# A change to a kernel

A Trainium2 kernel in Tile for eight cores. Each change is traced through the code before it is run; then its result is given, and at the end why.

## The inputs

From the reference program:

~~~python
D_MODEL = 1024
BATCH = 1
SEQ = 256
DEPTH = 1
N_MEM = 256
EPS = 1e-6
GLA_HEADS = 4
GLA_DK = D_MODEL // 16
GLA_DV = D_MODEL // 8
GLA_RANK = 16
GLA_GATE_NORMALIZER = 16.0
GLA_CHUNK = 64
MOBA_HEADS = 4
MOBA_DH = D_MODEL // 16
MOBA_BLOCK = 256
MOBA_TOPK = 3
MOBA_QBLOCK = 128
MEM_HEADS = 4
MEM_DH = D_MODEL // 16
GLA_QK_W = GLA_HEADS * GLA_DK
GLA_V_W = GLA_HEADS * GLA_DV
MOBA_W = MOBA_HEADS * MOBA_DH
MEM_W = MEM_HEADS * MEM_DH
D_MIX = GLA_V_W + MOBA_W + MEM_W
IN_SPLITS = (GLA_QK_W, GLA_QK_W, GLA_V_W, GLA_V_W, GLA_RANK, MOBA_W, MOBA_W, MOBA_W, MEM_W)
D_IN = sum(IN_SPLITS)
N_GROUPS = 4
EXPERTS_PER_GROUP = 8
N_EXPERTS = N_GROUPS * EXPERTS_PER_GROUP
MOE_TOPK = 2
MOE_FF = D_MODEL // 2
MOE_BLOCK = 128
kernel_name = 'hymba_gla_moba_mem_hmoe_layer'
_drawn_inputs = setup_float32
def setup_float32(seed: int = 0) -> dict:
    key = jax.random.key(0)
    ks = jax.random.split(key, 24)
    L = DEPTH
    def nrm(k, shape, fan_in):
        return jax.random.normal(k, shape, jnp.float32) * fan_in ** -0.5
    def gain(k, shape):
        return 1.0 + 0.02 * jax.random.normal(k, shape, jnp.float32)
    return {
        'x': jax.random.normal(ks[0], (BATCH, SEQ, D_MODEL), jnp.float32),
        'mem': jax.random.normal(ks[1], (BATCH, N_MEM, D_MODEL), jnp.float32),
        'attn_norm_g': gain(ks[2], (L, D_MODEL)),
        'mem_norm_g': gain(ks[3], (L, D_MODEL)),
        'w_in': nrm(ks[4], (L, D_MODEL, D_IN), D_MODEL),
        'w_gla_gk': nrm(ks[5], (L, GLA_RANK, GLA_QK_W), GLA_RANK),
        'b_gla_gk': 0.1 * jax.random.normal(ks[6], (L, GLA_QK_W), jnp.float32),
        'gla_out_norm_g': gain(ks[7], (L, GLA_DV)),
        'moba_q_norm_g': gain(ks[8], (L, MOBA_DH)),
        'moba_k_norm_g': gain(ks[9], (L, MOBA_DH)),
        'w_mem_kv': nrm(ks[10], (L, D_MODEL, 2 * MEM_W), D_MODEL),
        'mem_q_norm_g': gain(ks[11], (L, MEM_DH)),
        'mem_k_norm_g': gain(ks[12], (L, MEM_DH)),
        'w_out': nrm(ks[13], (L, D_MIX, D_MODEL), D_MIX),
        'ffn_norm_g': gain(ks[14], (L, D_MODEL)),
        'w_router_group': nrm(ks[15], (L, D_MODEL, N_GROUPS), D_MODEL),
        'b_router_group': 0.01 * jax.random.normal(ks[16], (L, N_GROUPS), jnp.float32),
        'w_router_expert': nrm(ks[17], (L, N_GROUPS, D_MODEL, EXPERTS_PER_GROUP), D_MODEL),
        'b_router_expert': 0.01 * jax.random.normal(ks[18], (L, N_GROUPS, EXPERTS_PER_GROUP), jnp.float32),
        'w_gate': nrm(ks[19], (L, N_EXPERTS, D_MODEL, MOE_FF), D_MODEL),
        'w_up': nrm(ks[20], (L, N_EXPERTS, D_MODEL, MOE_FF), D_MODEL),
        'w_down': nrm(ks[21], (L, N_EXPERTS, MOE_FF, D_MODEL), MOE_FF),
    }
def setup_float32(seed=0):
    import zlib
    import numpy as np
    out = dict(_drawn_inputs(seed))
    spreads = {}
    factors = {'mem_norm_g': 8.0,
     'gla_out_norm_g': 25.131,
     'moba_q_norm_g': 29.929,
     'moba_k_norm_g': 29.432,
     'mem_q_norm_g': 8.0,
     'mem_k_norm_g': 8.0,
     'b_router_group': 62.178,
     'b_router_expert': 25.006,
     'b_gla_gk': 2.903,
     'ffn_norm_g': 8.0}
    for name, (base, spread) in spreads.items():
        noise = np.random.default_rng([zlib.crc32(name.encode()), seed]).standard_normal(out[name].shape)
        drawn = base * np.exp(spread * noise) if base else spread * noise
        out[name] = jnp.asarray(drawn.astype(out[name].dtype))
    for name, factor in factors.items():
        out[name] = (out[name] * factor).astype(out[name].dtype)
    return out
def setup_inputs():
    return {k: jnp.asarray(v).astype(jnp.bfloat16) for k, v in setup_float32(0).items()}
~~~

## The kernel

This version passes the check below. Parts that the changes do not touch are left out, as marked.

~~~python
import numpy as np
import concourse.bass as bass
from concourse import mybir
F32 = mybir.dt.float32
BF = mybir.dt.bfloat16
U8 = mybir.dt.uint8
ALU = mybir.AluOpType
ACT = mybir.ActivationFunctionType
AX = mybir.AxisListType
EPS = 1e-6
NEG = -1.0e30
G8 = [list(range(8))]
CAP = 32
CAP = 32
ORDERED = {mybir.EngineType.PE, mybir.EngineType.Activation, mybir.EngineType.DVE, mybir.EngineType.Pool}
CAP = 32
def input_shard_spec():
    ax = ("core_a", "core_b", "hbm")
    return {
        "w_gate": (None, ax),
        "w_up": (None, ax),
        "w_down": (None, ax),
    }
def kernel(tc, ins, outs):
    nc = tc.nc
    V, S, P, T = nc.vector, nc.scalar, nc.gpsimd, nc.tensor
# ... lines 27 to 29 left out
    NS = mybir.DependencyInfo(mybir.DependencyClass.NoSync, mybir.DependencyReason.DATA)
    SY = mybir.DependencyInfo(mybir.DependencyClass.Sync, mybir.DependencyReason.DATA)
    def behind(later, earlier):
        tc.add_manual_dep(later.ins, earlier.ins.name, NS, reason="order")
    with tc.sbuf_pool(name="sb", bufs=1) as sb, tc.psum_pool(name="pp", bufs=8) as pp:
        def ps(shape, dt=F32, name="ps"):
            return pp.tile(shape, dt, name=name, tag="bank")
        cur = [sb]
        def st(shape, dt, name):
            return cur[0].tile(shape, dt, name=name, tag=name)
        def flat(a):
            return a.rearrange("p a b -> p (a b)")
        pro = tc.manual_schedule(engines=ORDERED)
# ... lines 43 to 45 left out
        S.dma_start(out=x_sb[:, 0], in_=ins["x"][0, 0:128])
# ... lines 47 to 82 left out
        ident = st([128, 128], F32, "ident")
        P.memset(ident[:], 0.0)
        P.affine_select(out=ident[:], in_=ident[:], pattern=[[-1, 128]], compare_op=ALU.not_equal, fill=1.0, base=0, channel_multiplier=1)
        dps = ps([128, 512], F32, "dps")
        def warm(n, o):
            for _ in range(n):
                T.matmul(o, lhsT=dum[:, 0:128], rhs=dum[:, 0:o.shape[1]], start=True, stop=True)
        warm(3, dps[:])
        def gains(src, name):
            gp_ = ps([128, 8], BF, "gtp")
            T.transpose(gp_[:], src[:], identb[0:8, 0:8])
            g = st([128, 8], F32, name)
            V.tensor_copy(g[:], gp_[:])
            return g
        def rsqrt(o, v, scale, name):
            ln = st(list(v.shape), F32, name + "_ln")
            S.activation(ln[:], v, ACT.Ln, bias=epst[0:v.shape[0], 0:1], scale=scale)
            S.activation(o, ln[:], ACT.Exp, scale=-0.5)
# ... lines 101 to 103 left out
            def __init__(self, src, name):
                self.src = src
                self.hi = [st([128, 256], BF, name + "h%d" % k) for k in range(8)]
                self.lo = [st([128, 256], BF, name + "l%d" % k) for k in range(8)]
                self.tp = [ps([128, 2, 256], BF, "tp") for b in range(4)]
            def ev(self, k):
                g, tp = self.gT[:, k:k + 1], self.tp[k // 2][:, k % 2]
                S.activation(self.hi[k][:], tp, ACT.Copy, scale=g)
                V.scalar_tensor_tensor(self.lo[k][:], tp, g, self.hi[k][:], ALU.mult, ALU.subtract)
            def tr(self, k, t):
                T.transpose(self.tp[k // 2][:, k % 2, 128 * t:128 * t + 128], self.src[:, t, 128 * k:128 * k + 128], identb[:])
        EVEN, ODD = (0, 2, 4, 6), (1, 3, 5, 7)
        xsh = st([128, 2, 2, 64], BF, "xsh")
        xs8 = st([128, 2, 128], BF, "xs8")
        x8T = st([128, 256], BF, "x8T")
# ... lines 119 to 152 left out
        def x_copies():
            for t in range(2):
                P.tensor_copy(xsh[:, t, 0], x_sb[:, t, bass.ds(pid * 64, 64)])
                P.tensor_copy(xsh[:, t, 1].rearrange("p (s j) -> p s j", s=2), x_sb[:, t, 512:1024].rearrange("p (s c) -> p s c", s=2)[:, :, bass.ds(pid * 32, 32)])
                P.tensor_copy(xs8[:, t], x_sb[:, t].rearrange("p (d k) -> p d k", k=8)[:, :, bass.ds(pid, 1)].rearrange("p d o -> p (d o)"))
# ... lines 158 to 161 left out
        def late_small():
            P.dma_start(out=gh_b[:, 0], in_=ins["ffn_norm_g"][0, bass.ds(pid * 64, 64)].partition_broadcast(128))
            for q in range(2):
                P.dma_start(out=gh_b[:, 1, 32 * q:32 * q + 32], in_=ins["ffn_norm_g"][0, bass.ds(pid * 32 + (512 + 256 * q), 32)].partition_broadcast(128))
            P.dma_start(out=brb[:, 0:4], in_=ins["b_router_group"][0].partition_broadcast(128))
            P.dma_start(out=brb[:, 4:36], in_=ins["b_router_expert"][0].rearrange("g e -> (g e)").partition_broadcast(128))
        def w_in(c0, n):
            return ins["w_in"][0, :, bass.ds(c0, n)].rearrange("(k p) c -> p k c", p=128)
        def proj_T(pt, W, nt, k):
            for i, a in enumerate((nt.hi, nt.lo)):
                T.matmul(pt, lhsT=W[:, k], rhs=a[k][:], start=(k == 0 and i == 0), stop=(k == 7 and i == 1))
        def proj_tok(pt, W, nt, t):
            for k in range(8):
                for i, a in enumerate((nt.hi, nt.lo)):
                    T.matmul(pt, lhsT=a[k][:, 128 * t:128 * t + 128], rhs=W[:, k], start=(k == 0 and i == 0), stop=(k == 7 and i == 1))
        class Router:
            def load(self):
                self.wrg = st([128, 8, 4], BF, "wrg")
                self.wre = st([128, 4, 64], BF, "wre")
                self.gf = st([128, 8], BF, "gf")
                P.dma_start(out=self.wrg[:], in_=ins["w_router_group"][0].rearrange("(p k) g -> p k g", k=8))
                P.dma_start(out=self.wre[:], in_=ins["w_router_expert"][0].rearrange("g (p k) e -> p g (k e)", k=8))
                P.dma_start(out=self.gf[:], in_=ins["ffn_norm_g"][0].rearrange("(p k) -> p k", k=8))
# ... lines 185 to 198 left out
            def fold_pe(self, wor):
                wv8 = wor[:].rearrange("p (d k) -> p d k", k=8)
                for k in range(8):
                    T.transpose(self.wtp[:, k], wv8[:, :, k], identb[:])
            def fold_ev(self, evac):
                self.wt = st([128, 8, 128], BF, "wt")
                if evac:
                    evac(self.wt[:], self.wtp[:])
            def combine(self, wcp):
                self.combine_pe(wcp)
                self.combine_ev(wcp)
            def combine_pe(self, wcp):
                for k in range(8):
                    for i, w in enumerate((self.wrh, self.wrl)):
                        T.matmul(wcp[:], lhsT=self.wt[:, k], rhs=w[:, k], start=(k == 0 and i == 0), stop=(k == 7 and i == 1))
            def combine_ev(self, wcp):
                self.wc = st([128, 36], F32, "wc")
                V.tensor_copy(self.wc[:], wcp[:])
            def logits(self, mx):
                lgp = ps([128, 2, 36], F32, "lgp")
                for t in range(2):
                    tt = slice(128 * t, 128 * t + 128)
                    for i in range(2):
                        T.matmul(lgp[:, t], lhsT=x8T[:, tt], rhs=self.own[i][:], start=i == 0, stop=False)
                    T.matmul(lgp[:, t], lhsT=mx[:, tt], rhs=self.wc[:], start=False, stop=True)
                V.tensor_copy(msgl[:], lgp[:])
        def out_proj(mb, wor):
            m5 = msg1[:].rearrange("p r (t b j) -> p r t b j", t=2, b=2)
            for t in range(2):
                for b in range(2):
                    po = ps([128, 512], F32, "po")
                    T.matmul(po[:], lhsT=mb[:, 128 * t:128 * t + 128], rhs=wor[:, 512 * b:512 * b + 512], start=True, stop=True)
                    if b:
                        V.tensor_copy(m5[:, :, t, 1].rearrange("p r (s j) -> p s r j", s=2), po[:].rearrange("p (s r j) -> p s r j", s=2, r=8))
                    else:
                        S.copy(m5[:, :, t, 0], po[:].rearrange("p (r j) -> p r j", r=8))
        chain = [None]
        def after(d):
            if chain[0] is not None:
                tc.add_manual_dep(d.ins, chain[0].name, NS, reason="order")
            chain[0] = d.ins
            return d
        bulk = []
        def load(o, i):
            d = after(nc.sync.dma_start(out=o, in_=i))
            n = 3 if 10 <= len(bulk) < 26 else 5
            if len(bulk) >= 5:
                tc.add_manual_dep(d.ins, bulk[-n].ins.name, SY, reason="throttle")
            bulk.append(d)
        def early_bulk():
            for o, i in pieces[1:3]:
                nc.sync.dma_start(out=o, in_=i)
        with tc.If(pid < 4) as cmp, tc.sbuf_pool(name="arm_a", bufs=1) as cur[0], tc.manual_schedule(engines=ORDERED):
# ... lines 252 to 258 left out
            gob = st([128, 1], BF, "gob")
            rt = Router()
            nc.sync.dma_start(out=wlr[:, :, 0:16], in_=ins["w_in"][0, :, 1536:1552].rearrange("(k p) c -> p k c", p=128))
            nc.sync.dma_start(out=wqk[:, :, 0:64], in_=w_in(h * 64, 64))
# ... lines 263 to 275 left out
            D = st([128, 2, 128], F32, "D")
            for t in range(2):
                P.tensor_scalar(D[:, t], ident[:], rsx[:, t:t + 1], None, ALU.mult)
            P.dma_start(out=gob[:], in_=ins["gla_out_norm_g"][0].unsqueeze(1))
            sgn = st([128, 1], F32, "sgn")
# ... lines 281 to 291 left out
            P.memset(am[:], 0.0)
            rt.load()
            x_copies()
            gobf = st([128, 1], F32, "gobf")
            P.tensor_copy(gobf[:], gob[:])
            rt.prep()
            late_small()
            qkp = ps([128, 256], F32, "qkp")
# ... lines 300 to 302 left out
            zp = ps([128, 256], F32, "zp")
            vp = [ps([128, 128], F32, "vp") for t in range(2)]
            rp = ps([128, 256], F32, "rp")
            def lr(ks):
                for i, a in enumerate((nt.hi, nt.lo)):
                    for g, k in enumerate(ks):
                        T.matmul(lrp[32 * g:32 * g + 32], lhsT=wlr[:, k], rhs=a[k][:], start=(ks == EVEN and i == 0), stop=(ks == ODD and i == 1), tile_position=(0, 32 * g))
            lr(EVEN)
            for k in EVEN:
                proj_T(qkp[:], wqk, nt, k)
            T.matmul(rsbp[:], lhsT=onesf[:, 0:128], rhs=flat(D[:]), start=True, stop=True)
            T.matmul(gkp[:, 0:2], lhsT=rep[:].rearrange("p a b -> p (a b)"), rhs=wgk_b[:].unsqueeze(1).to_broadcast([16, 2, 64]), start=True, stop=True)
            T.matmul(gkp[:, 2, 0:1], lhsT=rep2[:].rearrange("p a b -> p (a b)"), rhs=bgk_b[:], start=True, stop=True)
            rsb = st([128, 256], F32, "rsb")
            S.copy(rsb[:], rsbp[:])
            lr(ODD)
            wgk = st([128, 128], F32, "wgk")
# ... lines 320 to 331 left out
            ze = st([128, 256], F32, "ze")
            S.activation(za[:], zp[:], ACT.Abs, bias=bgk[:, 0:1])
            V.tensor_scalar(zm[:], zp[:], bgk[:, 0:1], 0.0, ALU.add, ALU.min)
            S.activation(ze[:], za[:], ACT.Exp, scale=-1.0)
            S.activation(ze[:], ze[:], ACT.Ln, bias=1.0)
            qks = st([128, 2, 128], F32, "qks")
            V.tensor_tensor(flat(qks[:]), qkp[:], rsb[:], ALU.mult)
            for k in range(8):
                proj_T(rp[:], wrr, nt, k)
            for t in range(2):
                proj_tok(vp[t][:], wv, nt, t)
            cum = st([128, 2, 128], F32, "cum")
            V.tensor_tensor_scan(flat(cum[:]), zm[:], ze[:], 0.0, ALU.add, ALU.subtract)
            cb = st([128, 2], F32, "cb")
            V.tensor_scalar(cb[:], cum[:, :, 63], sgn[:, 0:1], -1.0, ALU.mult, ALU.mult)
            V.tensor_scalar(cb[:], cb[:], lnq[:, 0:1], None, ALU.add)
            fx = st([64, 1], F32, "fx")
            V.tensor_tensor(fx[:], cum[0:64, 1, 63:64], cum[0:64, 0, 63:64], ALU.subtract)
# ... lines 350 to 352 left out
            for t in range(2):
                S.activation(e12[:, t], cum[:, t], ACT.Exp, scale=sgn[:, 0:1], bias=cb[:, t:t + 1])
            ki = st([64, 2, 128], F32, "ki")
            qd = st([64, 2, 128], F32, "qd")
            V.tensor_tensor(flat(ki[:]), flat(qks[64:128]), flat(e12[64:128]), ALU.mult)
            V.tensor_tensor(flat(qd[:]), flat(qks[0:64]), flat(e12[0:64]), ALU.mult)
            S.activation(fx[:], fx[:], ACT.Exp, scale=1.0 / 16)
            v = st([128, 2, 128], F32, "v")
            for t in range(2):
                S.activation(v[:, t], vp[t][:], ACT.Copy, scale=rsx[:, t:t + 1])
            sg = st([128, 256], F32, "sg")
            x8p = ps([128, 256], BF, "x8p")
            for t in range(2):
                T.transpose(x8p[:, 128 * t:128 * t + 128], xs8[:, t], identb[:])
            rt.wtp = ps([128, 8, 128], BF, "wtp")
            rt.fold_pe(wor)
            ktp = ps([128, 64], F32, "ktp")
            apm = ps([128, 2, 128], F32, "apm")
# ... lines 371 to 374 left out
            wcp_w = ps([128, 512], F32, "wcp_w")
            T.transpose(ktp[:], ki[:, 0], ident[0:64, 0:64])
            for t in range(2):
                T.matmul(apm[:, t], lhsT=ki[:, t], rhs=qd[:, t], start=True, stop=True)
            kt = st([128, 64], F32, "kt")
            S.copy(kt[:], ktp[:])
            S.activation(sg[:], rps[:], ACT.Exp, scale=-1.0)
            V.copy_predicated(am[:], mask[:], apm[:])
            T.matmul(sp[:], lhsT=kt[:], rhs=v[:, 0], start=True, stop=True)
            sst = st([64, 128], F32, "sst")
            S.activation(sst[:], sp[:], ACT.Copy, scale=fx[:, 0:1])
            S.activation(sg[:], sg[:], ACT.Ln, bias=1.0)
            S.activation(sg[:], sg[:], ACT.Exp, scale=-1.0)
            T.matmul(op[:, 0:128], lhsT=v[:, 0], rhs=am[:, 0], start=True, stop=True)
            T.matmul(op[:, 128:256], lhsT=v[:, 1], rhs=am[:, 1], start=True, stop=False)
# ... lines 390 to 397 left out
            rsqrt(ors[:], osp[:], 1.0 / 128, "ors")
            S.copy(x8T[:], x8p[:])
            rt.fold_ev(S.copy)
            mx = st([128, 256], F32, "mx")
            mb = st([128, 256], BF, "mb")
            V.tensor_tensor(mb[:], osg[:], ors[:], ALU.mult)
            P.tensor_tensor(mx[:], osg[:], ors[:], ALU.mult)
            out_proj(mb, wor)
            rt.combine(wcp)
            rt.logits(mx)
            warm(14, wcp_w[:])
        with cmp.Else(), tc.sbuf_pool(name="arm_b", bufs=1) as cur[0], tc.manual_schedule(engines=ORDERED):
            h = pid % 4
# ... lines 411 to 415 left out
            wor = st([128, 1024], BF, "wor")
            rt = Router()
            for o, c0 in ((wq2[:, :, 0:64], 1552), (wq2[:, :, 64:128], 2320)):
                nc.sync.dma_start(out=o, in_=w_in(h * 64 + c0, 64))
# ... lines 420 to 424 left out
            for i in range(2):
                nc.sync.dma_start(out=wmm[:, :, 64 - 64 * i:128 - 64 * i], in_=ins["w_mem_kv"][0, :, bass.ds(h * 64 + 256 * i, 64)].rearrange("(k p) c -> p k c", p=128))
            for i in range(2):
                nc.sync.dma_start(out=wor[64 * i:64 * i + 64], in_=ins["w_out"][0, bass.ds(h * 64 + 512 + 256 * i, 64)])
            early_bulk()
            bd = st([128, 128], F32, "bd")
            P.memset(bd[:], 0.0)
            P.memset(bd[0:64, 0:64], 1.0)
            P.memset(bd[64:128, 64:128], 1.0)
            onec = st([128, 64], BF, "onec")
            P.memset(onec[:], 1.0)
            sm = st([128, 384], F32, "sm")
            dist = sm[:, 0:256]
            P.iota(dist, pattern=[[-1, 256]], base=128, channel_multiplier=1, allow_small_or_imprecise_dtypes=True)
            gq4 = st([128, 2], BF, "gq4")
            for j, pair in enumerate((("moba_q_norm_g", "mem_q_norm_g"), ("moba_k_norm_g", "mem_k_norm_g"))):
                for i, n in enumerate(pair):
                    P.dma_start(out=gq4[64 * i:64 * i + 64, j:j + 1], in_=ins[n][0].unsqueeze(1))
            slope = st([128, 1], F32, "slope")
            P.dma_start(out=slope[:], in_=slope_tab[bass.ds(h, 1)].rearrange("a p c -> p (a c)"))
            epx = st([128, 2], F32, "epx")
            epm = st([128, 2], F32, "epm")
            rsm = st([128, 2], F32, "rsm")
            mss = st([128, 3], F32, "mss")
            V.tensor_scalar(epx[:], ssx[:, 0:2], EPS / 1024, EPS * EPS, ALU.mult, ALU.add)
            Dx = st([128, 2, 128], BF, "Dx")
            Dm = st([128, 2, 128], BF, "Dm")
            for t in range(2):
                P.tensor_scalar(Dx[:, t], ident[:], epx[:, t:t + 1], 64.0, ALU.mult, ALU.mult)
            x_copies()
            rt.load()
            gqf = st([128, 2], F32, "gqf")
            gqk = st([128, 1], F32, "gqk")
            P.tensor_copy(gqf[:], gq4[:])
            P.tensor_tensor(gqk[:], gqf[:, 0:1], gqf[:, 1:2], ALU.mult)
            P.tensor_scalar(gqk[:], gqk[:], 0.125, None, ALU.mult)
            bias = st([128, 384], F32, "bias")
            P.tensor_scalar(dist, dist, slope[:, 0:1], -1.0, ALU.mult, ALU.mult)
            qT = st([128, 256], F32, "qT")
            kT = st([128, 256], F32, "kT")
            mkT = st([128, 256], F32, "mkT")
            vT = st([128, 256], F32, "vT")
            q2 = ps([128, 256], F32, "q2")
            kv = ps([128, 256], F32, "kv")
            gtm = ps([128, 8], BF, "gtm")
            nrp = ps([128, 260], F32, "nrp")
            nm = NT(mem_sb, "m")
            mkv = ps([128, 256], F32, "mkv")
            s1 = ps([128, 384], F32, "s1")
            x8p = ps([128, 256], BF, "x8p")
            s2 = [ps([128, 256], F32, "s2")]
            rt.wtp = ps([128, 8, 128], BF, "wtp")
            s2.append(ps([128, 256], F32, "s2"))
            vp = [ps([128, 2, 64], F32, "vp") for i in range(2)]
            sqq = st([128, 256], F32, "sqq")
            ksq = st([128, 256], F32, "ksq")
            rq = st([128, 2, 2], F32, "rq")
            for k in EVEN:
                proj_T(q2[:], wq2, nt, k)
            T.transpose(gtm[:], gsm[:], identb[0:8, 0:8])
            nm.gT = st([128, 8], F32, "gm_")
            S.copy(nm.gT[:], gtm[:])
            for k in EVEN:
                for t in range(2):
                    nm.tr(k, t)
                    nm.tr(k + 1, t)
            for k in ODD:
                proj_T(q2[:], wq2, nt, k)
            for k in range(8):
                proj_T(kv[:], wkv, nt, k)
            for k in EVEN + ODD:
                nm.ev(k)
            wpx = ps([128, 512], F32, "wpx")
            wcp = ps([128, 36], F32, "wcp")
            vs = st([128, 2, 2, 64], F32, "vs")
            segs = [(sm[:, 0:128], 128, None), (sm[:, 128:384], 256, None), (s2[0][:], 256, rq[:, 0, 1:2]), (s2[1][:], 256, rq[:, 1, 1:2])]
            nms = [st([128, 1], F32, "nm%d" % i) for i in range(4)]
            P.affine_select(out=bias[:, 128:384], in_=dist, pattern=[[-1, 256]], compare_op=ALU.is_ge, fill=NEG, base=128, channel_multiplier=1)
            P.tensor_copy(bias[:, 0:128], bias[:, 256:384])
            rt.prep()
            late_small()
            S.activation(junk[:], mem_sb[:, 0], ACT.Square, accum_out=mss[:, 0:1])
            V.scalar_tensor_tensor(junk2[:, 0:512], mem_sb[:, 1, 0:512], 1.0, mem_sb[:, 1, 0:512], ALU.mult, ALU.mult, accum_out=mss[:, 1:2])
            T.matmul(nrp[0:64, 0:256], lhsT=onec[:], rhs=flat(Dx[:]), start=True, stop=False)
            S.activation(ksq[0:64], kv[0:64], ACT.Square)
            S.activation(junk[:, 512:1024], mem_sb[:, 1, 512:1024], ACT.Square, accum_out=mss[:, 2:3])
            for k in EVEN:
                proj_T(mkv[:], wmm, nm, k)
            T.matmul(nrp[0:64, 0:256], lhsT=bd[0:64, 0:64], rhs=ksq[0:64], start=False, stop=True)
            S.activation(sqq[:], q2[:], ACT.Square)
            S.copy(vT[64:128], kv[64:128])
            V.tensor_tensor(mss[:, 1:2], mss[:, 1:2], mss[:, 2:3], ALU.add)
            V.tensor_scalar(epm[:], mss[:, 0:2], EPS / 1024, EPS * EPS, ALU.mult, ALU.add)
            for t in range(2):
                V.tensor_scalar(Dm[:, t], ident[:], epm[:, t:t + 1], 64.0, ALU.mult, ALU.mult)
            V.tensor_scalar(qT[:], q2[:], gqk[:, 0:1], None, ALU.mult)
            S.activation(ksq[0:64], nrp[0:64, 0:256], ACT.Ln, scale=1.0 / 64)
            S.activation(ksq[0:64], ksq[0:64], ACT.Exp, scale=-0.5)
            V.tensor_tensor(kT[0:64], kv[0:64], ksq[0:64], ALU.mult)
            for k in ODD:
                proj_T(mkv[:], wmm, nm, k)
            S.activation(ksq[64:128], mkv[64:128], ACT.Square)
            S.copy(vT[0:64], mkv[0:64])
            for t in range(2):
                T.matmul(nrp[:, 256 + 2 * t:258 + 2 * t], lhsT=sqq[:, 128 * t:128 * t + 128], rhs=bd[:].rearrange("p (a b) -> p a b", b=64)[:, :, 0], start=True, stop=True)
            for t in range(2):
                T.transpose(vp[0][:, t], vT[64:128, 128 * t:128 * t + 128], ident[64:128, 64:128])
            T.matmul(nrp[64:128, 0:256], lhsT=onec[:], rhs=flat(Dm[:]), start=True, stop=False, tile_position=(0, 64))
            T.matmul(nrp[64:128, 0:256], lhsT=bd[64:128, 64:128], rhs=ksq[64:128], start=False, stop=True)
            T.matmul(s1[:, 0:128], lhsT=qT[0:64, 0:128], rhs=kT[0:64, 0:128], start=True, stop=True)
            T.matmul(s1[:, 128:384], lhsT=qT[0:64, 128:256], rhs=kT[0:64, 0:256], start=True, stop=True)
            for t in range(2):
                S.activation(vs[:, 0, t], vp[0][:, t], ACT.Copy, scale=rsx[:, t:t + 1])
            for t in range(2):
                S.activation(rq[:, t], nrp[:, 256 + 2 * t:258 + 2 * t], ACT.Ln, bias=epx[:, t:t + 1], scale=1.0 / 64)
            S.activation(flat(rq[:]), flat(rq[:]), ACT.Exp, scale=-0.5)
            S.activation(ksq[64:128], nrp[64:128, 0:256], ACT.Ln, scale=1.0 / 64)
            S.activation(ksq[64:128], ksq[64:128], ACT.Exp, scale=-0.5)
            rsqrt(rsm[:], mss[:, 0:2], 1.0 / 1024, "rsm")
            for t in range(2):
                T.transpose(vp[1][:, t], vT[0:64, 128 * t:128 * t + 128], ident[0:64, 0:64])
            rt.fold_pe(wor)
            for t in range(2):
                T.transpose(x8p[:, 128 * t:128 * t + 128], xs8[:, t], identb[:])
            warm(3, wpx[:])
            V.scalar_tensor_tensor(sm[:, 0:128], s1[:, 0:128], rq[:, 0, 0:1], bias[:, 0:128], ALU.mult, ALU.add)
            V.scalar_tensor_tensor(sm[:, 128:384], s1[:, 128:384], rq[:, 1, 0:1], bias[:, 128:384], ALU.mult, ALU.add)
            V.tensor_reduce(nms[0][:], segs[0][0], AX.X, ALU.max, negate=True)
            V.tensor_tensor(mkT[64:128], mkv[64:128], ksq[64:128], ALU.mult)
            for t in range(2):
                T.matmul(s2[t][:], lhsT=qT[64:128, 128 * t:128 * t + 128], rhs=mkT[64:128, 0:256], start=True, stop=True)
            prs, dens = [], []
            for i, (src, n, sc) in enumerate(segs):
                dens.append(st([128, 1], F32, "den%d" % i))
                prs.append(st([128, n], F32, "pr%d" % i))
            def soft_a(i):
                src, n, sc = segs[i]
                if i:
                    V.tensor_reduce(nms[i][:], src, AX.X, ALU.max, negate=True)
                if sc is None:
                    S.activation(prs[i][:], src, ACT.Exp, bias=nms[i][:, 0:1], accum_out=dens[i][:])
                else:
                    V.tensor_scalar(nms[i][:], nms[i][:], sc, None, ALU.mult)
                    S.activation(prs[i][:], src, ACT.Exp, bias=nms[i][:, 0:1], scale=sc, accum_out=dens[i][:])
            def soft_b(i):
                V.reciprocal(dens[i][:], dens[i][:])
                V.tensor_scalar(prs[i][:], prs[i][:], dens[i][:, 0:1], None, ALU.mult)
            pts = [ps([128, 384 if i == 0 else 256], F32, "pt") for i in range(3)]
            pTs = [st([128, 384 if i == 0 else 256], F32, "pTs%d" % i) for i in range(3)]
            oT = ps([128, 256], F32, "oT")
            oT2 = ps([128, 256], F32, "oT2")
            mb = st([128, 256], BF, "mb")
            mx = st([128, 256], F32, "mx")
            warm(3, wpx[:])
            soft_a(0)
            soft_a(1)
            soft_b(0)
            soft_a(2)
            soft_b(1)
            for t in range(2):
                S.activation(vs[:, 1, t], vp[1][:, t], ACT.Copy, scale=rsm[:, t:t + 1])
            soft_a(3)
            soft_b(2)
            soft_b(3)
            T.transpose(pts[0][:, 0:128], prs[0][:], ident[:])
            for j in range(2):
                T.transpose(pts[0][:, 128 + 128 * j:256 + 128 * j], prs[1][:, 128 * j:128 * j + 128], ident[:])
            S.copy(pTs[0][:], pts[0][:])
            for j in range(2):
                T.transpose(pts[1][:, 128 * j:128 * j + 128], prs[2][:, 128 * j:128 * j + 128], ident[:])
            S.copy(pTs[1][:], pts[1][:])
            T.matmul(oT[0:64, 0:128], lhsT=vs[:, 0, 0], rhs=pTs[0][:, 0:128], start=True, stop=True)
            for j in range(2):
                T.matmul(oT[0:64, 128:256], lhsT=vs[:, 0, j], rhs=pTs[0][:, 128 + 128 * j:256 + 128 * j], start=j == 0, stop=j == 1)
            S.copy(mb[0:64], oT[0:64])
            V.tensor_copy(mx[0:64], oT[0:64])
            for j in range(2):
                T.transpose(pts[2][:, 128 * j:128 * j + 128], prs[3][:, 128 * j:128 * j + 128], ident[:])
            V.tensor_copy(pTs[2][:], pts[2][:])
            for i in range(2):
                for j in range(2):
                    T.matmul(oT2[64:128, 128 * i:128 * i + 128], lhsT=vs[:, 1, j], rhs=pTs[1 + i][:, 128 * j:128 * j + 128], start=j == 0, stop=j == 1)
            warm(2, wpx[:])
            S.copy(mb[64:128], oT2[64:128])
            V.tensor_copy(mx[64:128], oT2[64:128])
            rt.fold_ev(None)
            out_proj(mb, wor)
            S.copy(x8T[:], x8p[:])
            S.copy(rt.wt[:], rt.wtp[:])
            rt.combine(wcp)
            rt.logits(mx)
        cur[0] = sb
        chain[0] = cmp.cond_inst
        for o, i in pieces[3:]:
            load(o, i)
        BLOCKS = ((0, 0, 64), (512, 64, 32), (768, 96, 32))
        main = tc.manual_schedule(engines=ORDERED - {mybir.EngineType.Pool})
        main.__enter__()
        all1 = st([128, 8, 256], BF, "all1")
        with tc.collective(replica_groups=G8, shared_outs=[all1[:]], sems=1, stream="a") as cc:
            (recv,) = cc.sems
            cc.remote_dma_broadcast_einops(all1[:], msg1[:], remote_sem=recv, rearrange="R p S f -> S p R f")
            cc.wait_inc(recv, 16, acquire=[all1[:]])
        alll = st([128, 8, 72], F32, "alll")
        with tc.collective(replica_groups=G8, shared_outs=[alll[:]], sems=1, stream="l") as cc:
            (recv,) = cc.sems
            cc.remote_dma_broadcast_einops(alll[:], flat(msgl[:]), remote_sem=recv, repeat="R p f -> S p R f")
            cc.wait_inc(recv, 16, acquire=[alll[:]])
        wps = ps([128, 512], F32, "wps")
        warm(4, wps[:])
        xp = [ps([128, 128], F32, "xp") for t in range(2)]
        for t in range(2):
            T.matmul(xp[t][:], lhsT=identb[:], rhs=xsh[:, t].rearrange("p b j -> p (b j)"), start=True, stop=False)
            for r in range(8):
                T.matmul(xp[t][:], lhsT=identb[:], rhs=all1[:, r, 128 * t:128 * t + 128], start=False, stop=r == 7)
        warm(14, wps[:])
        msg2 = st([128, 16, 8, 2], BF, "msg2")
        ssf = st([128, 2], F32, "ssf")
        sj = st([128, 128], F32, "sj")
        xn = st([128, 2, 128], F32, "xn")
        for t in range(2):
            V.tensor_tensor(msg2[:, :, 0:4, t], xp[t][:, 0:64].rearrange("p (c i) -> p c i", i=4), gh_b[:, 0].rearrange("p (c i) -> p c i", i=4), ALU.mult)
            V.tensor_tensor(msg2[:, :, 4:8, t].rearrange("p c (s i) -> p s c i", s=2), xp[t][:, 64:128].rearrange("p (s c i) -> p s c i", s=2, i=2), gh_b[:, 1].rearrange("p (s c i) -> p s c i", s=2, i=2), ALU.mult)
            S.activation(sj[:], xp[t][:], ACT.Square, accum_out=ssf[:, t:t + 1])
        for t in range(2):
            S.copy(xn[:, t], xp[t][:])
        all2 = st([128, 8, 256], BF, "all2")
        alls = st([128, 8, 2], F32, "alls")
        with tc.collective(replica_groups=G8, shared_outs=[all2[:], alls[:]], sems=2, stream="b") as cc:
            ra, rb = cc.sems
            cc.remote_dma_broadcast_einops(all2[:], msg2[:].rearrange("p c k t -> p (c k t)"), remote_sem=ra, repeat="R p f -> S p R f")
            cc.remote_dma_broadcast_einops(alls[:], ssf[:], remote_sem=rb, repeat="R p f -> S p R f")
            cc.wait_inc(rb, 16, acquire=[alls[:]])
            cc.wait_inc(ra, 16, acquire=[all2[:]])
        red = st([128, 2, 36], F32, "red")
        V.tensor_reduce(flat(red[:]), alll[:].rearrange("p r c -> p c r"), AX.X, ALU.add)
        ss2 = st([128, 2], F32, "ss2")
        V.tensor_reduce(ss2[:], alls[:].rearrange("p r c -> p c r"), AX.X, ALU.add)
        rs2 = st([128, 2], F32, "rs2")
        rsqrt(rs2[:], ss2[:], 1.0 / 1024, "rs2")
        for i in range(6):
            T.matmul(wps[:], lhsT=all2[:, i, 0:128], rhs=dum[:], start=True, stop=True)
        L = st([128, 2, 36], F32, "L")
        for t in range(2):
            V.scalar_tensor_tensor(L[:, t], red[:, t], rs2[:, t:t + 1], brb[:], ALU.mult, ALU.add)
        def bc(a, n):
            return a.unsqueeze(2).to_broadcast([128, 2, n])
        mg = st([128, 2], F32, "mg")
        V.tensor_reduce(mg[:], L[:, :, 0:4], AX.X, ALU.max)
        gm = st([128, 2, 4], F32, "gm")
        V.tensor_tensor(gm[:], L[:, :, 0:4], bc(mg[:], 4), ALU.is_lt)
        lem = st([128, 2, 32], F32, "lem")
        lem4 = lem[:].rearrange("p t (g e) -> p t g e", g=4)
        for t in range(2):
            V.scalar_tensor_tensor(lem4[:, t], gm[:, t].unsqueeze(2).to_broadcast([128, 4, 8]), NEG, L[:, t, 4:36].rearrange("p (g e) -> p g e", g=4), ALU.mult, ALU.add)
        m8 = st([128, 2, 8], F32, "m8")
        sel = st([128, 2, 32], BF, "sel")
        for t in range(2):
            V.max(m8[:, t], lem[:, t])
        V.tensor_tensor(sel[:], lem[:], m8[:, :, 1:2].to_broadcast([128, 2, 32]), ALU.is_ge)
        cp = ps([128, 2, 32], F32, "cp")
        T.matmul(cp[:, 0], lhsT=trib[:], rhs=sel[:, 0], start=True, stop=True)
        T.matmul(cp[:, 1], lhsT=onesb[:], rhs=sel[:, 0], start=True, stop=False)
        T.matmul(cp[:, 1], lhsT=trib[:], rhs=sel[:, 1], start=False, stop=True)
        warm(2, wps[:])
        eg = st([128, 2, 4], F32, "eg")
        sg2 = st([128, 2], F32, "sg2")
        V.tensor_tensor(eg[:], L[:, :, 0:4], bc(mg[:], 4), ALU.subtract)
        S.activation(eg[:], eg[:], ACT.Exp)
        lo4 = st([128, 2, 5], F32, "lo4")
        V.tensor_tensor(lo4[:, :, 0:4], lem[:, :, bass.ds(pid * 4, 4)], m8[:, :, 0:1].to_broadcast([128, 2, 4]), ALU.subtract)
        V.tensor_tensor(lo4[:, :, 4:5], m8[:, :, 1:2], m8[:, :, 0:1], ALU.subtract)
        ex = st([128, 2, 5], F32, "ex")
        S.activation(ex[:], lo4[:], ACT.Exp)
        S.preload_act_table_set("silu_and_others")
        pxo = st([128, 2, 4], F32, "pxo")
        V.scalar_tensor_tensor(pxo[:], sel[:, :, bass.ds(pid * 4, 4)], 1000.0, cp[:, :, bass.ds(pid * 4, 4)], ALU.mult, ALU.add)
        pk = [st([128, 4, 32], BF, "pk%d" % t) for t in range(2)]
        for t in range(2):
            V.tensor_tensor(pk[t][:], pxo[:, t].unsqueeze(2).to_broadcast([128, 4, 32]), iot[:].unsqueeze(1).to_broadcast([128, 4, 32]), ALU.is_equal)
        px = st([128, 2, 32], F32, "px")
        V.scalar_tensor_tensor(flat(px[:]), flat(sel[:]), 1000.0, flat(cp[:]), ALU.mult, ALU.add)
        V.tensor_reduce(sg2[:], eg[:], AX.X, ALU.add)
        ww = st([128, 2, 1], F32, "ww")
        V.scalar_tensor_tensor(ww[:], ex[:, :, 4:5], 1.0, sg2[:].unsqueeze(2), ALU.add, ALU.mult)
        V.reciprocal(ww[:], ww[:])
        gv = st([128, 2, 5], F32, "gv")
# ... lines 712 to 716 left out
        def hk(t, k):
            return all2[:].rearrange("p r f -> p (r f)").rearrange("p (m k t) -> p m k t", k=8, t=2)[:, :, k, t]
        hs = [st([128, 4, 128], BF, "hs%d" % b) for b in range(2)]
        pkf = [a[:].rearrange("p e c -> p (e c)") for a in pk]
        for b in range(2):
            gp = ps([128, 4, 128], F32, "gp")
            for k in range(4):
                for t in range(2):
                    T.matmul(gp[:, k], lhsT=hk(t, 4 * b + k), rhs=pkf[t], start=t == 0, stop=t == 1)
            (V.tensor_copy if b else S.copy)(hs[b][:], gp[:])
        slp = ps([128, 42], F32, "slp")
        for t in range(2):
# ... lines 729 to 733 left out
        rsl = st([128, 5], F32, "rsl")
        V.tensor_tensor(rsl[:], sl[:, 0:5], sl[:, 5:10], ALU.add)
        gj = st([128, 4], F32, "gj")
        gate = st([128, 1], F32, "gate")
        V.scalar_tensor_tensor(gj[:], rsl[:, 0:4], 1.0, bmask[:], ALU.mult, ALU.mult, accum_out=gate[:])
        mci = st([1, 1], mybir.dt.int32, "mci")
        V.tensor_reduce(mci[:], slp[0:1, 10:42], AX.X, ALU.max)
        gps = ps([128, 512], F32, "gps")
        ups = [ps([128, 256], F32, "ups") for q in range(2)]
        tpp = [ps([128, 4, 256], BF, "tpp") for b in range(2)]
        htp = ps([128, 4, 128], BF, "htp")
        def expand(w, pt, c0, n):
            for k in range(8):
                for e in range(4):
                    T.matmul(pt[32 * e:32 * e + 32], lhsT=hs[k // 4][:, k % 4, 32 * e:32 * e + 32], rhs=w[:, e, k, c0:c0 + n], start=k == 0, stop=k == 7, tile_position=(0, 32 * e))
        pka = [st([128, 32, 32], BF, "pka%d" % t) for t in range(2)]
        allp = [st([128, 4, 256], BF, "allp%d" % b) for b in range(2)]
# ... lines 751 to 754 left out
        for t in range(2):
            V.tensor_tensor(pka[t][:], px[:, t].unsqueeze(2).to_broadcast([128, 32, 32]), iot[:].unsqueeze(1).to_broadcast([128, 32, 32]), ALU.is_equal)
        S.activation(sil[:], gps[:], ACT.Silu, scale=rsl[:, 4:5])
        for q in range(2):
            cq = slice(256 * q, 256 * q + 256)
            expand(wu, ups[q], 256 * q, 256)
            V.scalar_tensor_tensor(hid[:, cq], ups[q][:], rsl[:, 4:5], sil[:, cq], ALU.mult, ALU.mult)
        def overflow(mc):
            acc = st([128, 2, 1024], F32, "acc")
            V.memset(acc[:], 0.0)
            with tc.For_i(CAP, mc, CAP):
                V.tensor_scalar(pxo[:], pxo[:], -float(CAP), None, ALU.add)
                with tc.For_i(0, 4, 1) as e:
                    qk_ = st([128, 2, 32], BF, "qk")
# ... lines 769 to 781 left out
                    r2 = st([32, 5], F32, "r2")
                    V.tensor_tensor(r2[:], s2_[:, 0:5], s2_[:, 5:10], ALU.add)
                    gt2 = st([32, 1], F32, "gt2")
                    V.tensor_copy(gt2[:], r2[:, bass.ds(e, 1)])
                    pq = [ps([32, 512], F32, "pq") for i in range(2)]
                    for w, pt in ((wg, pq[0]), (wu, pq[1])):
                        for k in range(8):
                            T.matmul(pt[:], lhsT=h2[:, k], rhs=w[:, bass.ds(e, 1), k].rearrange("p o f -> p (o f)"), start=k == 0, stop=k == 7)
                    si2 = st([32, 512], F32, "si2")
                    hd2 = st([32, 512], BF, "hd2")
                    S.activation(si2[:], pq[0][:], ACT.Silu, scale=r2[:, 4:5])
                    V.scalar_tensor_tensor(hd2[:], pq[1][:], r2[:, 4:5], si2[:], ALU.mult, ALU.mult)
                    tq = ps([128, 4, 32], BF, "tq")
# ... lines 795 to 804 left out
                    for b in range(2):
                        yq = ps([32, 512], F32, "yq")
                        for k in range(4):
                            T.matmul(yq[:], lhsT=hT2[:, k], rhs=wd[:, bass.ds(e, 1), k, 512 * b:512 * b + 512].rearrange("p o f -> p (o f)"), start=k == 0, stop=k == 3)
                        V.tensor_scalar(y2[:, 512 * b:512 * b + 512], yq[:], gt2[:, 0:1], None, ALU.mult)
                    for t in range(2):
                        for b in range(2):
                            aq = ps([128, 512], F32, "aq")
                            T.matmul(aq[:], lhsT=qT2[:, 128 * t:128 * t + 128], rhs=y2[:, 512 * b:512 * b + 512], start=True, stop=True)
                            V.tensor_tensor(acc[:, t, 512 * b:512 * b + 512], acc[:, t, 512 * b:512 * b + 512], aq[:], ALU.add)
            om = st([128, 8, 256], BF, "om")
            for t in range(2):
# ... lines 817 to 823 left out
            os_ = st([128, 256], F32, "os_")
            V.tensor_reduce(os_[:], oa[:].rearrange("p r c -> p c r"), AX.X, ALU.add)
            V.tensor_tensor(xn[:].rearrange("p t c -> p (t c)"), xn[:].rearrange("p t c -> p (t c)"), os_[:], ALU.add)
        with tc.If(mc > CAP), tc.sbuf_pool(name="over", bufs=1) as cur[0]:
            overflow(mc)
        cur[0] = sb
        def place_T(b):
            for rr_ in range(4):
                r = 4 * b + rr_
                for t in range(2):
                    T.transpose(tpp[b][:, rr_, 128 * t:128 * t + 128], pka[t][:, 4 * r:4 * r + 4].rearrange("p e c -> p (e c)"), identb[:])
# ... lines 835 to 838 left out
        for b in range(2):
            place_T(b)
            S.copy(allp[b][:], tpp[b][:])
        all3 = st([128, 2, 1024], BF, "all3")
        yb = [st([128, 8, w], BF, "yb%d" % c0) for c0, o0, w in BLOCKS]
# ... lines 844 to 849 left out
        def down(b, es):
            c0, o0, w = BLOCKS[b]
            for k in range(4):
                for q in range(2):
                    cq = c0 + 4 * w * q
                    for e in es:
                        first.append(T.matmul(yp[b][q][32 * e:32 * e + 32], lhsT=hT[:, k, 32 * e:32 * e + 32], rhs=wd[:, e, k, cq:cq + 4 * w], start=k == 0, stop=k == 3, tile_position=(0, 32 * e)))
        def send(b):
            S.activation(flat(yb[b][:, 0:4]), yp[b][0][:], ACT.Copy, scale=gate[:, 0:1])
            V.tensor_scalar(flat(yb[b][:, 4:8]), yp[b][1][:], gate[:, 0:1], None, ALU.mult)
            with tc.collective(replica_groups=G8, shared_outs=[yr[b][:]], sems=1, stream="d%d" % b) as cc:
                (recv,) = cc.sems
                if b == 0:
                    tc.add_manual_dep(cc.rebase().ins, first[0].ins.name, SY, reason="after the branch")
                cc.remote_dma_broadcast_einops(yr[b][:], yb[b][:], remote_sem=recv, rearrange="R p S f -> S p R f")
                cc.wait_inc(recv, 16, acquire=[yr[b][:]])
        def final(b):
            c0, o0, w = BLOCKS[b]
            for t in range(2):
                for r in range(8):
                    T.matmul(fp[b][:, t], lhsT=allp[r // 4][:, r % 4, 128 * t:128 * t + 128], rhs=yr[b][:, r], start=r == 0, stop=r == 7)
            V.tensor_tensor(m3[b][:], fp[b][:], xn[:, :, o0:o0 + w], ALU.add)
            dst = all3[:, :, c0:c0 + 8 * w]
            with tc.collective(replica_groups=G8, shared_outs=[dst], sems=1, stream="e%d" % b) as cc:
                (recv,) = cc.sems
                cc.remote_dma_broadcast_einops(dst.rearrange("p t (r c) -> p t r c", r=8), m3[b][:], remote_sem=recv, repeat="R p t c -> S p t R c")
                cc.wait_inc(recv, 16, acquire=[dst])
            nc.sync.dma_start(out=out[0, :, c0:c0 + 8 * w].rearrange("(t p) c -> p t c", p=128), in_=dst)
# ... lines 878 to 891 left out
~~~

## The check

Each version is built for the chip and then run in the instruction-level simulator with its race detector on. The run must end, and the outputs must be finite and agree with the reference within bounds. A version can fail by a data race, a semaphore race, a deadlock, NaN or inf, wrong values, a read of memory that it has not written, or a refusal by the build. The simulator fills memory that was never written with NaN and refuses most reads of bytes that still belong to an earlier tile. Tile gives a tile its slot at its first write; tiles of one tag take their slots in the order in which the code first writes them, while other ready work may be reordered; a deadlock over slots is found when the kernel is built.

## Change 1, to the kernel above

~~~diff
--- before.py
+++ after.py
@@ -467,15 +467,18 @@
             q2 = ps([128, 256], F32, "q2")
             kv = ps([128, 256], F32, "kv")
             gtm = ps([128, 8], BF, "gtm")
-            nrp = ps([128, 260], F32, "nrp")
+            nrp = ps([128, 256], F32, "nrp")
             nm = NT(mem_sb, "m")
             mkv = ps([128, 256], F32, "mkv")
-            s1 = ps([128, 384], F32, "s1")
+            s1b = ps([128, 256], F32, "s1")
             x8p = ps([128, 256], BF, "x8p")
             s2 = [ps([128, 256], F32, "s2")]
             rt.wtp = ps([128, 8, 128], BF, "wtp")
             s2.append(ps([128, 256], F32, "s2"))
-            vp = [ps([128, 2, 64], F32, "vp") for i in range(2)]
+            vq = [ps([128, 256], F32, "vp") for i in range(2)]
+            vp = [a[:, 0:128].rearrange("p (t c) -> p t c", t=2) for a in vq]
+            s1 = [vq[0][:, 128:256], s1b[:]]
+            rqp = vq[1][:, 128:132]
             sqq = st([128, 256], F32, "sqq")
             ksq = st([128, 256], F32, "ksq")
             rq = st([128, 2, 2], F32, "rq")
@@ -524,35 +527,35 @@
             for k in ODD:
                 proj_T(mkv[:], wmm, nm, k)
             S.activation(ksq[64:128], mkv[64:128], ACT.Square)
+            for t in range(2):
+                T.matmul(rqp[:, 2 * t:2 * t + 2], lhsT=sqq[:, 128 * t:128 * t + 128], rhs=bd[:].rearrange("p (a b) -> p a b", b=64)[:, :, 0], start=True, stop=True)
+            for t in range(2):
+                S.activation(rq[:, t], rqp[:, 2 * t:2 * t + 2], ACT.Ln, bias=epx[:, t:t + 1], scale=1.0 / 64)
+            S.activation(flat(rq[:]), flat(rq[:]), ACT.Exp, scale=-0.5)
             S.copy(vT[0:64], mkv[0:64])
-            for t in range(2):
-                T.matmul(nrp[:, 256 + 2 * t:258 + 2 * t], lhsT=sqq[:, 128 * t:128 * t + 128], rhs=bd[:].rearrange("p (a b) -> p a b", b=64)[:, :, 0], start=True, stop=True)
             for t in range(2):
                 T.transpose(vp[0][:, t], vT[64:128, 128 * t:128 * t + 128], ident[64:128, 64:128])
             T.matmul(nrp[64:128, 0:256], lhsT=onec[:], rhs=flat(Dm[:]), start=True, stop=False, tile_position=(0, 64))
             T.matmul(nrp[64:128, 0:256], lhsT=bd[64:128, 64:128], rhs=ksq[64:128], start=False, stop=True)
-            T.matmul(s1[:, 0:128], lhsT=qT[0:64, 0:128], rhs=kT[0:64, 0:128], start=True, stop=True)
-            T.matmul(s1[:, 128:384], lhsT=qT[0:64, 128:256], rhs=kT[0:64, 0:256], start=True, stop=True)
+            T.matmul(s1[0], lhsT=qT[0:64, 0:128], rhs=kT[0:64, 0:128], start=True, stop=True)
+            T.matmul(s1[1], lhsT=qT[0:64, 128:256], rhs=kT[0:64, 0:256], start=True, stop=True)
             for t in range(2):
                 S.activation(vs[:, 0, t], vp[0][:, t], ACT.Copy, scale=rsx[:, t:t + 1])
-            for t in range(2):
-                S.activation(rq[:, t], nrp[:, 256 + 2 * t:258 + 2 * t], ACT.Ln, bias=epx[:, t:t + 1], scale=1.0 / 64)
-            S.activation(flat(rq[:]), flat(rq[:]), ACT.Exp, scale=-0.5)
             S.activation(ksq[64:128], nrp[64:128, 0:256], ACT.Ln, scale=1.0 / 64)
             S.activation(ksq[64:128], ksq[64:128], ACT.Exp, scale=-0.5)
             rsqrt(rsm[:], mss[:, 0:2], 1.0 / 1024, "rsm")
             for t in range(2):
                 T.transpose(vp[1][:, t], vT[0:64, 128 * t:128 * t + 128], ident[0:64, 0:64])
+            V.scalar_tensor_tensor(sm[:, 0:128], s1[0], rq[:, 0, 0:1], bias[:, 0:128], ALU.mult, ALU.add)
+            V.tensor_tensor(mkT[64:128], mkv[64:128], ksq[64:128], ALU.mult)
+            V.scalar_tensor_tensor(sm[:, 128:384], s1[1], rq[:, 1, 0:1], bias[:, 128:384], ALU.mult, ALU.add)
+            V.tensor_reduce(nms[0][:], segs[0][0], AX.X, ALU.max, negate=True)
+            for t in range(2):
+                T.matmul(s2[t][:], lhsT=qT[64:128, 128 * t:128 * t + 128], rhs=mkT[64:128, 0:256], start=True, stop=True)
             rt.fold_pe(wor)
             for t in range(2):
                 T.transpose(x8p[:, 128 * t:128 * t + 128], xs8[:, t], identb[:])
             warm(3, wpx[:])
-            V.scalar_tensor_tensor(sm[:, 0:128], s1[:, 0:128], rq[:, 0, 0:1], bias[:, 0:128], ALU.mult, ALU.add)
-            V.scalar_tensor_tensor(sm[:, 128:384], s1[:, 128:384], rq[:, 1, 0:1], bias[:, 128:384], ALU.mult, ALU.add)
-            V.tensor_reduce(nms[0][:], segs[0][0], AX.X, ALU.max, negate=True)
-            V.tensor_tensor(mkT[64:128], mkv[64:128], ksq[64:128], ALU.mult)
-            for t in range(2):
-                T.matmul(s2[t][:], lhsT=qT[64:128, 128 * t:128 * t + 128], rhs=mkT[64:128, 0:256], start=True, stop=True)
             prs, dens = [], []
             for i, (src, n, sc) in enumerate(segs):
                 dens.append(st([128, 1], F32, "den%d" % i))
@@ -569,47 +572,47 @@
             def soft_b(i):
                 V.reciprocal(dens[i][:], dens[i][:])
                 V.tensor_scalar(prs[i][:], prs[i][:], dens[i][:, 0:1], None, ALU.mult)
-            pts = [ps([128, 384 if i == 0 else 256], F32, "pt") for i in range(3)]
+            pts = [ps([128, 512 if i == 0 else 256], F32, "pt") for i in range(3)]
             pTs = [st([128, 384 if i == 0 else 256], F32, "pTs%d" % i) for i in range(3)]
             oT = ps([128, 256], F32, "oT")
-            oT2 = ps([128, 256], F32, "oT2")
+            oT2 = [ps([128, 128], F32, "oT2")[:], pts[0][:, 384:512]]
             mb = st([128, 256], BF, "mb")
             mx = st([128, 256], F32, "mx")
-            warm(3, wpx[:])
+            rt.fold_ev(None)
             soft_a(0)
             soft_a(1)
+            soft_a(2)
+            soft_a(3)
             soft_b(0)
-            soft_a(2)
             soft_b(1)
+            soft_b(2)
             for t in range(2):
                 S.activation(vs[:, 1, t], vp[1][:, t], ACT.Copy, scale=rsm[:, t:t + 1])
-            soft_a(3)
-            soft_b(2)
             soft_b(3)
             T.transpose(pts[0][:, 0:128], prs[0][:], ident[:])
             for j in range(2):
                 T.transpose(pts[0][:, 128 + 128 * j:256 + 128 * j], prs[1][:, 128 * j:128 * j + 128], ident[:])
-            S.copy(pTs[0][:], pts[0][:])
+            S.copy(pTs[0][:], pts[0][:, 0:384])
             for j in range(2):
                 T.transpose(pts[1][:, 128 * j:128 * j + 128], prs[2][:, 128 * j:128 * j + 128], ident[:])
             S.copy(pTs[1][:], pts[1][:])
+            for j in range(2):
+                T.transpose(pts[2][:, 128 * j:128 * j + 128], prs[3][:, 128 * j:128 * j + 128], ident[:])
+            V.tensor_copy(pTs[2][:], pts[2][:])
             T.matmul(oT[0:64, 0:128], lhsT=vs[:, 0, 0], rhs=pTs[0][:, 0:128], start=True, stop=True)
             for j in range(2):
                 T.matmul(oT[0:64, 128:256], lhsT=vs[:, 0, j], rhs=pTs[0][:, 128 + 128 * j:256 + 128 * j], start=j == 0, stop=j == 1)
+            S.copy(x8T[:], x8p[:])
             S.copy(mb[0:64], oT[0:64])
-            V.tensor_copy(mx[0:64], oT[0:64])
-            for j in range(2):
-                T.transpose(pts[2][:, 128 * j:128 * j + 128], prs[3][:, 128 * j:128 * j + 128], ident[:])
-            V.tensor_copy(pTs[2][:], pts[2][:])
             for i in range(2):
                 for j in range(2):
-                    T.matmul(oT2[64:128, 128 * i:128 * i + 128], lhsT=vs[:, 1, j], rhs=pTs[1 + i][:, 128 * j:128 * j + 128], start=j == 0, stop=j == 1)
-            warm(2, wpx[:])
-            S.copy(mb[64:128], oT2[64:128])
-            V.tensor_copy(mx[64:128], oT2[64:128])
-            rt.fold_ev(None)
+                    T.matmul(oT2[i][64:128], lhsT=vs[:, 1, j], rhs=pTs[1 + i][:, 128 * j:128 * j + 128], start=j == 0, stop=j == 1)
+            S.copy(mb[64:128, 0:128], oT2[0][64:128])
+            V.tensor_copy(mb[64:128, 128:256], oT2[1][64:128])
+            V.tensor_copy(mx[0:64], oT[0:64])
+            S.copy(mx[64:128, 0:128], oT2[0][64:128])
+            V.tensor_copy(mx[64:128, 128:256], oT2[1][64:128])
             out_proj(mb, wor)
-            S.copy(x8T[:], x8p[:])
             S.copy(rt.wt[:], rt.wtp[:])
             rt.combine(wcp)
             rt.logits(mx)
~~~

### Trace

1. Hunks in order.
 - PSUM tiles: `nrp` shrinks from 260 to 256 columns. `s1` [128,384] becomes `s1b` [128,256]. `vq` is two [128,256] banks; `vp[i]` is a view of columns 0:128, `s1[0]` is `vq[0][:, 128:256]`, `s1[1]` is `s1b`, `rqp` is `vq[1][:, 128:132]`.
 - The `rq` matmuls and their Ln/Exp move up and use `rqp`. The scores go to `s1[0]`, `s1[1]`. The `sm`, `mkT`, `nms[0]` and `s2` work moves ahead of `fold_pe`.
 - `pts[0]` grows to 512 columns. `oT2` becomes a [128,128] tile plus `pts[0][:, 384:512]`. Two warm calls go, `fold_ev(None)` moves up, and all `soft_a` precede all `soft_b`.
 - `pts[2]` transposes and copy, the `x8T` copy and the `mb`/`mx` copies are reordered and split over two engines.

2. Shapes. `nrp` users are now `[0:64, 0:256]` and `[64:128, 0:256]`; both fit, and no printed line uses columns 256:260 any more. 512 fp32 is 2 KiB, exactly one bank, so `pts[0]` fits. `vp[0][:, t]` is [128,64], the shape of a transpose of `vT[64:128, 128t:128t+128]`. `s1[0]` is 128 wide, `s1[1]` 256; the `sm` destinations 0:128 and 128:384 match. `S.copy(pTs[0][:], pts[0][:, 0:384])` has 384 on both sides. `oT2[i][64:128]` is [64,128], matching 64 columns of `vs[:, 1, j]` and 128 of `pTs`. Closed.

3. Do eight banks suffice, by first-write order? In the arm: `q2`, `gtm`, four `tp`, `kv` make 7; `nrp` is 8. `mkv` is ninth and needs `gtm` or a `tp`: `S.copy(nm.gT[:], gtm[:])` and the `nm.ev(k)` loop are earlier on Activation and Vector. After that the live ones are `q2`, `kv`, `nrp`, `mkv`.
 Next comes `vq[1]` (the rq matmuls) as fifth, `vq[0]` sixth, `s1b` seventh, `s2[0]` eighth, `s2[1]` ninth. `q2` ends at `V.tensor_scalar(qT[:], q2[:], ...)` and `kv` at the `kT` multiply, both earlier than any PE line needing the ninth slot. So seven are live: `nrp`, `mkv`, `vq[1]`, `vq[0]`, `s1b`, and both `s2`.
 `wtp` is eighth. `x8p` needs one: `nrp` ends with the `ksq[64:128]` Ln, `mkv` with the `mkT` multiply, which the `s2` matmul already needed. No cycle.

4. Later slots. After `sm` is formed, `vq[0]` and `s1b` are free. Live: `vq[1]`, `s2[0]`, `s2[1]`, `wtp`, `x8p`, `wpx` (6), then `pts[0]`, `pts[1]` (8), and `pts[2]` as ninth. The first transposes wait on `soft_b(0)`, which on Vector follows `soft_a(3)`; `s2[0]` and `s2[1]` are last read by the Exp of `soft_a(2)` and `soft_a(3)`, and `wpx` has no access after `warm(3, wpx[:])`. So `pts[2]`, `oT` and the `oT2` tile find slots. At `po`, `x8p` is gone as well, because `S.copy(x8T[:], x8p[:])` now comes before `out_proj`; `wtp` remains until after it. The four `po` tiles are drained one by one by Vector or Activation. `wcp` and `lgp` follow. No slot deadlock appears.

5. Is `rqp` valid when read, and what does sharing with `vp[1]` do? PE writes `rqp[:, 2t:2t+2]` from `sqq`, whose Square is earlier on Activation, and `bd`. Activation Ln reads it with `epx`, formed early. Then Exp, then `S.copy(vT[0:64], mkv[0:64])`. The `vp[1]` transposes need that copy, so they follow the Ln reads twice over: by `vT` and by the dependency on the shared bank. The transposes use columns 0:128 only, and no accumulation is open. `rq` feeds `sm`, and `segs[2]`, `segs[3]` later. Closed by the `vT` copy.

6. `vq[0]`: written by two transposes at 0:128, then `s1[0]` at 128:256 with start=True. The Trainium skill's PSUM page says `first_mm` clears bits and not data, so the transposed values stay. Activation reads `vp[0]` after the matmul in program order; Vector reads `s1[0]` after that. All three pairs are on different engines in one tensor's bank, and Tile serializes such pairs. Vector waits for Activation; Activation waits for PE; PE waits on neither for `s1[0]` beyond `kT` and `qT`, formed earlier. No cycle.

7. Can the two PE writers themselves collide? The transposes take `vT[64:128]`, rows 64 to 127. `s1[0]` takes `qT[0:64]`, rows 0 to 63. Both write all four quadrants of one bank, and two TensorE instructions in one bank get queue order only. The PSUM page warns that writes from different row tiles may collide in one bank × quadrant, even though matmuls complete in order. No semaphore separates them: `nrp`'s waits are on `Dm`, `ksq` and older reads.
 What lies between is `T.matmul(nrp[64:128, 0:256], lhsT=onec[:], ...)` with K=128, spanning all row groups including rows 64 to 127, streaming 256 columns, then the `bd[64:128]` matmul with another 256 columns. The first cannot run alongside the transposes as a disjoint row tile, since it needs their rows in columns 64 to 127. With in-order start and completion, `s1[0]` starts only after both have started. The transposes are therefore out of flight in practice, without an explicit wait. This closes by the full-row matmul, not by a semaphore, so some doubt remains if the detector demands one.

8. Other mixed-row banks. `vq[1]`: K=128 rq matmuls, then row-0 transposes, separated by the Activation reads. `pts[0]`: K=128 transposes and K=128 `oT2[1]`, no split rows. `nrp` keeps its own earlier order. Closed.

9. `pts[0]` reuse. PE fills 0:384, `S.copy` reads it, then `oT2[1]` writes `[64:128, 384:512]`, with j=0 start and j=1 stop back to back. No other `first_mm` enters that bank between the two, so the sum survives. The matmul follows the copy through `pTs` timing and the bank dependency; Vector then reads only partitions 64 to 127, which were written. `oT2[0]` is complete before its Activation reads.

10. Moved softmax. Each `i` has its own `nms`, `dens`, `prs`. `soft_a(1..3)` first reduce their own source; `soft_b(i)` follows its Exp through `dens` and `prs`. `sm` overwrites `dist`, whose Pool readers (the affine select and `bias` work) are earlier and tracked. `mkT` needs `ksq[64:128]`, whose Exp waits on `nrp` matmuls preceding the scores. PE's `s2` matmuls then wait on `mkT` only. `vs[:, 1]` waits for `rsm`, formed before. No engine waits on a later line of itself.

11. The tail. `mb` and `mx` are covered: rows 0:64 whole, rows 64:128 in column halves 0:128 and 128:256. `out_proj` and `logits` read them afterwards. `oT` is read by Activation then Vector, serialized. Every Vector operation has at most one PSUM tensor input. `fold_ev(None)` only names `wt`, which `S.copy(rt.wt[:], rt.wtp[:])` writes before `combine`. The lines of `prep` are left out and not altered. The removed warm calls only wrote `wpx`, which nothing reads.

12. Weighing. No certain fault was found. The riskiest access is `s1[0]` in the bank of the row-64 transposes; the K=128 `nrp` matmul between them closes it. A report of a PE bank conflict there is the leading alternative. The forecast is a pass.

Verdict before the run: it passes the check (chance of passing: 77 in 100).

### Result

The version failed with a data race.

~~~text
concourse.bass_interp.WorkerRaceCondition: Worker process crashed during simulation: 5 (exit code 1), 6 (exit code 1), 7 (exit code 1), 8 (exit code 1)
Worker 5 raised bass_rust.PsumBankConflict: PSUM bank conflict (core 4): PE WRITE(vp_647) and the earlier PE WRITE(vp_647) both use PSUM bank 0, partitions 0-31, and nothing orders them: the earlier instruction is PE instruction #187 and engine PE is only synchronized with PE instructions through #183. PSUM collision: two Tensor Engine matmuls from different row tiles (stationary operands at SBUF partitions 64 and 0, tiling mode 64x128) write the same PSUM bank quadrant (partitions 0-127 and 0-127) without ordering. The PE array runs different row tiles of one tiling mode concurrently; on trn2 [cut]
Prior Instruction I-791 :  PE Matmult out=[dt.float32@vp_647_set+64:[[256, 128], [1, 64]]] in=[dt.float32@ident_131_set+8256:[[128, 64], [1, 64]], dt.float32@vT_616_set+16512:[[256, 64], [1, 128]]] start_tensor_calc=True stop_tensor_calc=True is_transpose=True tile_size=(64, 128) tile_position=(64, 0)  update:S[PE_88]+=2 layer=timed_kernel
Current Instruction I-794 :  PE Matmult wait:S[DVE_88]>=30 out=[dt.float32@vp_647_set+128:[[256, 128], [1, 128]]] in=[dt.float32@kT_614_set:[[256, 64], [1, 128]], dt.float32@qT_613_set:[[256, 64], [1, 128]]] start_tensor_calc=True stop_tensor_calc=True tile_size=(64, 128) tile_position=(0, 0)  update:S[PE_88]++1 layer=timed_kernel
Prior Instruction Traceback:
File "kernel.py", line 537, in kernel
T.transpose(vp[0][:, t], vT[64:128, 128 * t:128 * t + 128], ident[64:128, 64:128])
Current Instruction Traceback:
File "kernel.py", line 540, in kernel
~~~

## Trying a fix

Step 7 found this fault. `I-791` is the prior `vp[0]` transpose from rows 64, and `I-794` the current `s1[0]` matmul from rows 0, mode 64x128. `s1[0]` needs a bank without row-64 writes: `vp[1]`'s transposes use row tile 0, so `s1[0]` and `rqp` exchange banks.

~~~diff
--- before.py
+++ after.py
@@ -478,6 +478,6 @@
             vq = [ps([128, 256], F32, "vp") for i in range(2)]
             vp = [a[:, 0:128].rearrange("p (t c) -> p t c", t=2) for a in vq]
-            s1 = [vq[0][:, 128:256], s1b[:]]
-            rqp = vq[1][:, 128:132]
+            s1 = [vq[1][:, 128:256], s1b[:]]
+            rqp = vq[0][:, 128:132]
             sqq = st([128, 256], F32, "sqq")
             ksq = st([128, 256], F32, "ksq")
~~~

In `vq[1]` both PE writers now use row tile 0, where queue order is enough. In `vq[0]` the full-row `rqp` matmuls are followed by Activation's Ln reads, and the row-64 transposes wait for those through the shared bank. The slot count stays the same. The new risks are that bank wait, no longer backed by a `vT` copy, and a second fault in the reordered tail; both look small. Chance of passing: 86 in 100.

The patched version passed the check.

The run confirms that the exchange of the two banks satisfies the check; the patched version was not run on a chip. The patch cures the fault and keeps the merged banks. The `vp[0]` transposes now wait for the Ln reads of `rqp`, and Vector's read of `s1[0]` waits for the `vp[1]` transposes in place of Activation's reads of `vp[0]`. No other printed bank calls for the same mend.

## Why change 1 failed

The deciding rule is on the Trainium skill's page on PSUM: writes from different row tiles of one tiling mode must not meet in one bank × quadrant unsynchronised. Tile gives two TensorE writes only queue order. Before the change, `s1` and each `vp` had PSUM tiles of their own. The page measures error 1004 or wrong sums for such concurrent writes. Whether the two `nrp` matmuls issued between keep this pair apart on a chip is unclear: not run.

The trace in hindsight. Step 7 found the exact pair and the rule, and wrote "No semaphore separates them", then closed with "The transposes are therefore out of flight in practice, without an explicit wait." It assumed that an intervening full-row matmul counts as ordering. The PSUM page asks for synchronisation by software. The operand slices `vT[64:128]` and `qT[0:64]` with the shared `vq[0]` were enough to forecast the conflict.

Step 6's "All three pairs are on different engines" holds for PE, Activation and Vector, but it leaves out the fourth pair, the transposes and the `s1[0]` matmul, which are both on PE and which Tile does not serialize; that pair was left to step 7. Step 12 ranked this access first as a risk but let that closure stand.

To carry over. When a change merges PSUM tiles into one bank, list the SBUF start partition of every TensorE writer; writers from different row tiles of one tiling mode in the same quadrants need a wait between them, and other matmuls issued between them are not one for the checker.
